# A change to a kernel

A Trainium2 kernel in raw Bass. Each change is traced through the code before it is run; then its result is given, and at the end why.

## The inputs

From the reference program:

~~~python
D_MODEL = 1024
BATCH = 1
SEQ = 256
DEPTH = 1
N_META = 16
NORM_EPS = 1e-6
HG_HEADS = 8
HG_DK = D_MODEL // HG_HEADS
HG_DV = D_MODEL // HG_HEADS
HG_WIDTH = HG_HEADS * HG_DK
HG_CHUNK = 16
MLA_HEADS = 8
QK_NOPE = 128
QK_ROPE = 64
V_HEAD = 128
Q_LORA = 256
KV_LORA = 256
ROPE_THETA = 10000.0
ATTN_BLOCK = 128
FFN_HIDDEN = ((8 * D_MODEL + 3 * 256 - 1) // (3 * 256)) * 256
IN_SIZES = (HG_WIDTH, HG_WIDTH, HG_WIDTH, HG_WIDTH,
            Q_LORA, KV_LORA, QK_ROPE,
            D_MODEL, D_MODEL)
IN_COLS = sum(IN_SIZES)
DEPTH_2 = 2
D_MIX = D_MODEL
D_CONV = D_MIX // 2
CONV_WIDTH = 31
N_HEADS = 8
HEAD_DIM = 64
D_ATTN = N_HEADS * HEAD_DIM
N_IDX_HEADS = 8
IDX_DIM = 64
TOPK_MAX = 256
Q_BLOCK = 64
POS_BLOCK = 128
LN_EPS = 1e-5
IDX_SCALE = IDX_DIM ** -0.5
IDX_W_SCALE = N_IDX_HEADS ** -0.5
DEEPNORM_ALPHA = (2.0 * DEPTH_2) ** 0.25
DEEPNORM_BETA = (8.0 * DEPTH_2) ** -0.25
D_IN = sum(IN_SIZES_2)
_drawn_inputs = setup_inputs
def setup_inputs(seed=0):
    out = dict(first_inputs(seed))
    for name, value in second_inputs(seed + 1).items():
        if name != "x":
            out[name + "_2"] = value
    return out
def setup_inputs(seed=0):
    import zlib
    import numpy as np
    out = dict(_drawn_inputs(seed))
    spreads = {}
    factors = {'b_gate': 6.228,
     'lb_logits': 2.87,
     'q_a_norm_g': 4.014,
     'kv_a_norm_g': 3.595,
     'ffn_post_g': 2.691,
     'conv_b_2': 8.0,
     'conv_ln_g_2': 8.0,
     'conv_ln_b_2': 8.0,
     'post_ln_g_2': 3.706,
     'post_ln_b_2': 4.009}
    for name, (base, spread) in spreads.items():
        noise = np.random.default_rng([zlib.crc32(name.encode()), seed]).standard_normal(out[name].shape)
        drawn = base * np.exp(spread * noise) if base else spread * noise
        out[name] = __import__('jax').numpy.asarray(drawn.astype(out[name].dtype))
    for name, factor in factors.items():
        out[name] = (out[name] * factor).astype(out[name].dtype)
    return out
~~~

## The kernel

This version passes the check below. Parts that the changes do not touch are left out, as marked.

~~~python
from contextlib import ExitStack
import numpy as np
import concourse.bass as bass
from concourse import mybir
F32 = mybir.dt.float32
F32R = mybir.dt.float32r
U32 = mybir.dt.uint32
ALU = mybir.AluOpType
ACT = mybir.ActivationFunctionType
P = 128
META = 16
SEQ = 256
L = META + SEQ
D = 1024
DC = D // P
# ... lines 16 to 19 left out
BIG = 3.0e38
# ... lines 21 to 23 left out
FFN = 2816
# ... lines 25 to 28 left out
DEPTH2 = 2
CONV_C = 512
CC = CONV_C // P
TAPS = 31
# ... lines 33 to 37 left out
ATT_SCALE = float(HD) ** -0.5
# ... lines 39 to 41 left out
CONST = {}
# ... lines 43 to 48 left out
def shape_constants():
    c = np.zeros((P, N_CONST), np.float32)
    def put(name, a):
        at, n = CONST[name]
        c[:a.shape[0], at:at + n] = a
    put("ident", np.eye(P, dtype=np.float32))
    rot = np.zeros((P, P), np.float32)
    for m in range(P):
        if m % 64 < 32:
            rot[m + 32, m] = -1.0
        else:
            rot[m - 32, m] = 1.0
    put("rot", rot)
    inv = (1.0 / (np.float32(10000.0) ** (np.arange(0, 64, 2, dtype=np.float32) / np.float32(64)))).astype(np.float32)
    ang = np.arange(L, dtype=np.float32)[None, :] * inv[np.arange(P) % 32][:, None]
    put("cos", np.cos(ang).astype(np.float32))
    put("sin", np.sin(ang).astype(np.float32))
    s, t = np.arange(P)[:, None], np.arange(P)[None, :]
    masks = [s == t]
    for lv in range(LEVELS):
        b = 1 << lv
        masks.append((s // (2 * b) == t // (2 * b)) & (s // b % 2 == 0) & (t // b % 2 == 1))
    put("level", np.concatenate(masks, 1).astype(np.float32))
    for name, first, rows in (("causal_m", 0, META), ("causal_0", META, P), ("causal_1", META + P, P)):
        n = CONST[name][1]
        mask = np.where(np.arange(n)[None, :] <= first + np.arange(rows)[:, None], 0.0, NEG).astype(np.float32)
        put(name, np.tile(mask, (P // rows, 1)))
    return c
VEC_LIST = [("mix_pre_g", 8), ("mix_post_g", 8), ("ffn_pre_g", 8), ("ffn_post_g", 8), ("b_gate", 16),
# ... lines 78 to 84 left out
N_VEC = _at
TAP_COL = [N_VEC, N_VEC + TAPS * CC]
N_COLS = N_VEC + 2 * TAPS * CC
# ... lines 88 to 100 left out
def pieces(item):
    if item.startswith("ffo"):
        return [(P, 0, 0, 6, P), (P, 6, 0, 5, P)]
    if item == "kpe":
        return [(2 * ROPE, 0, 0, DC, 2 * ROPE)]
    if item[2:] == "kw":
# ... lines 107 to 112 stand in the diff
DSA_TILES = 2 * HEADS
DSA_N = [DSA_TILES + 1, DSA_TILES]
DSA_LAG = 2
# ... lines 116 to 133 left out
TAPS_AT_GATE = {1: 18, 2: 23}
TAPS_AT_ROPE = [36, 40, 44, 48, 52]
TAPS_AT_IDX = {s: 52 + 5 * (s // 2 + 1) for s in range(1, 16, 2)}
def z_chunks(l, s):
# ... lines 138 to 148 stand in the diff
TURN_FILL = {2: (2,), 5: (3,)}
ORDER += [part("gate", 0), part("gate", 1)]
for _h in range(HEADS):
    ORDER += [part("gate", _c) for _c in TURN_FILL.get(_h, ())] + [("vT", _h)]
ORDER += LEVEL_FILL
# ... lines 154 to 168 left out
CHUNK = {c: i for i, c in enumerate(ORDER)}
# ... lines 170 to 179 left out
BANK = [_g % 2 for _g in range(len(ORDER))]
# ... lines 181 to 206 left out
def bass_blocks(nc, a, out):
    ctx = ExitStack()
    with ctx:
        def sb(name, shape, dt=F32):
            return ctx.enter_context(nc.sbuf_tensor(name, shape, dt))
        sems = {}
        def sem(name):
            if name not in sems:
                sems[name] = ctx.enter_context(nc.semaphore(name))
            return sems[name]
        ring = sb("ring", [P, SLOTS, ITEM_N])
        w_hi, w_lo = sb("w_hi", [P, PAIRS, PIECE_N], F32R), sb("w_lo", [P, PAIRS, PIECE_N], F32R)
        x_hi, x_lo = sb("x_hi", [P, DC, L], F32R), sb("x_lo", [P, DC, L], F32R)
        u_t = sb("u_t", [P, 4, L])
# ... lines 221 to 227 stand in the diff
        keep = sb("keep", [P, 2048])
        ZONE_A, ZONE_B = 10752, 13440
        zone_at = nc.sbuf_base
        zoneA = sb("zoneA", [P, ZONE_A])
        zoneB = sb("zoneB", [P, ZONE_B])
# ... lines 233 to 249 left out
        PS = ctx.enter_context(nc.psum_tensor("PS", [P, 8, 512], F32))
        def cst(name, rows=P):
            at, n = CONST[name]
            return const[0:rows, at:at + n]
        ident, rotm, cosT, sinT = cst("ident"), cst("rot"), cst("cos"), cst("sin")
# ... lines 255 to 257 left out
        lb, oml = small[:, 8:16], small[:, 16:24]
        lb_e0, lb_e1, lb_m = small[:, 24:32], small[:, 32:40], small[:, 40:48]
# ... lines 260 to 267 left out
        kn, kpe, kpr = z(HEADS, L), z(L), z(2, L)
# ... lines 269 to 321 left out
        x_tok = zoneB[:, 8992:8992 + 2 * D].rearrange("p (t d) -> p t d", t=2)
        m_tok = zoneB[:, 8992 + 2 * D:8992 + 4 * D].rearrange("p (t d) -> p t d", t=2)
        x_nrm = zoneB[:, 4224:4224 + 3 * D].rearrange("p (t d) -> p t d", t=3)
        x_sums, x_rs = small[:, 48:51], small[:, 52:55]
# ... lines 326 to 329 left out
        def piece_views(i):
            name, m = PIECES[i]
            width, row, col, rows, n = pieces(name)[m]
            src = slot(name)[:, row * width:(row + rows) * width].rearrange("p (k n) -> p k n", n=width)[:, :, col:col + n]
            return (src,) + tuple(w[:, i % PAIRS, 0:n * rows].rearrange("p (k n) -> p k n", n=n) for w in (w_hi, w_lo))
        def out_of_psum(eng, name, m=0):
            by, count = OUT[CHUNK[name, m]]
            eng.wait_ge(sem(by), count)
# ... lines 338 to 346 left out
        block = ctx.enter_context(nc.Block())
        @block.sync
# ... lines 349 to 355 stand in the diff
                if before in MLA_USED:
                    sp.wait_ge(sem("chunk_done"), CHUNK[MLA_USED[before]] + 1)
                elif before is not None:
                    sp.wait_ge(sem("w_lo"), SPLIT[before, len(pieces(before)) - 1] + 1)
# ... lines 360 to 363 left out
            def load(name, w, n):
                k = w.shape[1]
                free(name)
                full(name, sp.dma_start(slot(name)[:, 0:k * n].rearrange("p (k n) -> p k n", k=k), w))
            w_in = kview(a["w_in"][0])
            def load_cols(name, w, count, c0=0, first=0):
                for i in range(first, count):
# ... lines 371 to 379 stand in the diff
                dst = slot(name)[:, 0:DC * (n + 64)].rearrange("p (k n) -> p k n", k=DC)
                full(name, sp.dma_start(dst[:, :, 0:64], w[:, :, cols_:cols_ + 64]))
                full(name, sp.dma_start(dst[:, :, 64:64 + n], w[:, :, cols_:cols_ + n]))
            load_twice("kpe", w_in, ROPE, 4 * D + 512)
            load_cols("hg", w_in, 4)
# ... lines 385 to 394 left out
            for i in range(2 * FFN_ITEMS):
                c0 = i % 2 * FFN + i // 2 * 256
# ... lines 397 to 409 left out
            for half in range(2):
                for t in range(2):
                    out_of_psum(sp, "out", 2 * half + t)
                    cols_ = slice(half * 512, half * 512 + 512)
                    sp.dma_start(out[0, t * P:(t + 1) * P, cols_], out_tok[:, t, cols_]).then_inc(sem("stored"), 16)
            sp.wait_ge(sem("stored"), 4 * 16)
        @block.tensor
        def _(pe):
            mm = nc.tensor.matmul
            def bank_free(g):
                if BEFORE[g] is not None:
                    by, count = OUT[BEFORE[g]]
                    pe.wait_ge(sem(by), count)
            def done(ins):
                ins.then_inc(sem("chunk_done"), 1)
# ... lines 425 to 437 left out
            def chunk(name, m, x, t0=0, ready=None, free=None):
# ... lines 439 to 444 left out
                _, hi_w, lo_w = piece_views(SPLIT[name, m])
                hi_x, lo_x = x
                n = hi_x.shape[2] - t0
                rows = hi_w.shape[2]
# ... lines 449 to 454 left out
            def chunks_together(names, x, t0, ready, tail=2):
# ... lines 456 to 458 left out
                for name, m in names:
# ... lines 460 to 462 left out
                    _, hi_w, lo_w = piece_views(SPLIT[name, m])
# ... lines 464 to 488 left out
            def linear_norm(tag, chunks, n):
# ... lines 490 to 493 left out
                pe.wait_ge(sem(f"sq_{tag}"), DC)
                mm(PS[:, 2, 0:n], mean_of(D), sq[:, (DC - 1) % 2, 0:n], start=False, stop=True)\
# ... lines 496 to 505 stand in the diff
                nc.tensor.transpose(b[:, 0:META], x_nrm[0:META, 2, c * P:(c + 1) * P], ident[0:META, 0:META])
                for t in range(2):
                    last = nc.tensor.transpose(b[:, META + t * P:META + (t + 1) * P],
                                               x_nrm[:, t, c * P:(c + 1) * P], ident)
# ... lines 510 to 514 left out
            def turn_x(c):
# ... lines 516 to 519 left out
                for t in range(2):
                    last_ = nc.tensor.transpose(b[:, META + t * P:META + (t + 1) * P],
                                                x_tok[:, t, c * P:(c + 1) * P], ident)
                done(last_)
            for c in range(HEADS):
                chunk(*part("hg", c), X)
# ... lines 526 to 538 stand in the diff
                                           m_tok[0:META, 1, c * P:(c + 1) * P], ident[0:META, 0:META])
            done(last)
            wq = [slot(f"wqb{i}")[:, 0:2 * 768].rearrange("p (k h c) -> p k h c", k=2, h=4) for i in range(2)]
# ... lines 542 to 555 left out
            def rope(tag, i, src, bank):
                if i >= 2:
                    pe.wait_ge(sem(f"{tag}_roped"), i - 1)
                rows, n = src.shape
# ... lines 560 to 574 left out
            def attention_step(i, tag, steps, s_mm, o_mm, p_buf, pt_buf, probs, lag, o_banks):
# ... lines 576 to 581 left out
                if 0 <= j < n:
                    h, q0, nq, nk = steps[j]
                    pe.wait_ge(sem(f"{tag}_{probs}"), j + 1)
# ... lines 585 to 692 left out
            def ffo_chunk(c):
# ... lines 694 to 698 left out
                for q in range(4):
                    i0 = SPLIT[f"ffo{2 * c + q // 2}", q % 2]
                    split_ready(i0)
                    _, hi_w, lo_w = piece_views(i0)
# ... lines 703 to 712 left out
            for l in range(DEPTH2):
# ... lines 714 to 760 left out
                def dsa_attention(i):
                    A = f"{T}att"
                    if i < DSA_N[l]:
                        t, h, _, q0, nk = dsa_step(i)
# ... lines 765 to 775 left out
                    if 0 <= j < DSA_N[l]:
                        t, h, width, _, _ = dsa_step(j)
# ... lines 778 to 791 left out
                    if 0 <= j < DSA_TILES:
                        t, h, width, _, _ = dsa_step(j)
# ... lines 794 to 803 left out
                for s in range(DSA_N[l] + DSA_LAG + 1):
                    dsa_attention(s)
                    if s == CLN_STEP[l]:
                        pe.wait_ge(sem("acc_out"), 2 * l + 2)
                        pe.wait_ge(sem("first_taps"), CC)
# ... lines 809 to 846 left out
            for half in range(2):
                pe.wait_ge(sem("h_post"), DC * (DEPTH2 - 1) + 4 * half + 4)
                for t in range(2):
                    g = CHUNK["out", 2 * half + t]
                    bank_free(g)
                    for c in range(4):
                        last = nc.tensor.transpose(PS[:, BANK[g], c * P:(c + 1) * P],
                                                   hT[:, 4 * half + c, META + t * P:META + (t + 1) * P], ident)
                    done(last)
        @block.gpsimd
        def _(pool):
# ... lines 858 to 867 stand in the diff
                    lo_piece(i)
            def lo_x(tag, c, dst, src, hi_):
                pool.wait_ge(sem(f"hi_{tag}"), c + 1)
                sub(dst, src, hi_, ALU.subtract).then_inc(sem(f"lo_{tag}"), 1)
            def first_taps(l, c):
# ... lines 873 to 878 stand in the diff
                taps = meta_taps[c % 2]
                sub(taps, windows, w.to_broadcast([P, META, TAPS]), ALU.mult).then_inc(sem("first_tap"), 1)
                n = TAPS
# ... lines 882 to 887 left out
                bias = vec("conv_b_2", 4 * l + c).rearrange("p (t o) -> p t o", o=1).to_broadcast([P, META, 1])
                sub(acc[:, c, 0:META].rearrange("p (t o) -> p t o", o=1), taps[:, :, 0:1], bias, ALU.add)\
                    .then_inc(sem("first_taps"), 1)
# ... lines 891 to 897 stand in the diff
            lo_items("hg5", "mlo1")
            for h in range(HEADS):
# ... lines 900 to 950 left out
        def _(act):
            af = nc.scalar.activation
            def take(name, m, dst, f=ACT.Copy, rows=P, c0=0, n=L, view=None, count=True, ahead=True, **kw):
                g = CHUNK[name, m]
                act.wait_ge(sem("chunk_done"), g + 1)
                src = PS[0:rows, BANK[g], PS_AT[g] + c0:PS_AT[g] + c0 + n]
                ins = af(dst, view(src) if view else src, f, **kw)
                if count:
                    ins.then_inc(sem("chunk_out"), 1)
                    if g in ENDS and ahead:
                        round_piece(ENDS[g] + PAIRS)
            def round_after(name, m):
                g = CHUNK[name, m]
                act.wait_ge(sem("chunk_done"), g + 1)
                round_piece(ENDS[g] + PAIRS)
            def round_piece(i):
                if i < len(PIECES):
                    src, hi_w, _ = piece_views(i)
                    w_ready(act, PIECES[i][0])
                    af(hi_w, src, ACT.Copy).then_inc(sem("w_hi"), 1)
            def warm(f):
                act.wait_ge(sem("small"), 1)
                af(small[:, 4:5], small[:, 0:1], f)
            def split(tag, c, dst, src, ready):
                act.wait_ge(*ready)
                af(dst, src, ACT.Copy).then_inc(sem(f"hi_{tag}"), 1)
            def squares(tag, c, src, wait, n, added=False):
# ... lines 978 to 980 left out
                af(sq[:, c % 2, 0:n], src, ACT.Square).then_inc(sem(f"sq_{tag}"), 1)
            def std(tag, sums, bank, eps, dst, guard=None):
                act.wait_ge(sem(f"sum_{tag}"), sums)
                act.wait_ge(sem("small"), 1)
                if guard:
                    act.wait_ge(*guard)
# ... lines 987 to 1015 stand in the diff
            for tag, first in (("cq", 0), ("ckv", 2)):
                for c in range(2):
                    def ready():
                        out_of_psum(act, *part("c", first + c))
# ... lines 1020 to 1024 left out
                if tag == "cq":
                    take(*part("hg", 0), hq[:, 0, :])
                    take("start", 1, hT[:, 0, :])
# ... lines 1028 to 1036 stand in the diff
                take("wqb", HEADS + i, qpe[:, i, :], n=SEQ)
            for h in range(HEADS):
                take("wkvb", h, kn[:, h, :])
                if h == 0:
                    out_of_psum(act, *part("hg", HEADS - 1))
                af(hq[:, h, :], hq[:, h, :], ACT.Silu).then_inc(sem("q_silu"), 1)
                if h == 3 or h == 5:
                    round_piece(SPLIT[part("hg", HEADS + h // 5)])
            for x, (t0, n) in enumerate(KEY_CHUNKS):
                if n < P:
# ... lines 1047 to 1052 stand in the diff
                n = len(steps)
                def exp():
                    h, q0, nq, nk = steps[i]
# ... lines 1056 to 1064 left out
                if 0 <= j < n:
# ... lines 1066 to 1070 left out
                    af(pt_buf[:, j % 2, 0:width], PS[:, 4 + j % 2, 0:width], ACT.Copy).then_inc(sem(f"{tag}_pt_out"), 1)
                j = i - lag - 1
                if 0 <= j < n:
# ... lines 1074 to 1080 left out
                    else:
                        af(dst, PS[:, 6 + j % 2, 0:nq], ACT.Copy).then_inc(sem(f"{tag}_o_out"), 1)
                if i < n and late:
                    exp()
                if i < n and not late:
                    h, q0, nq, nk = steps[i]
                    act.wait_ge(sem(f"{tag}_inv"), i + 1)
                    af(p_buf[0:nq, i % (lag + 1), 0:nk], p_buf[0:nq, i % (lag + 1), 0:nk], ACT.Copy,
                       scale=r_buf[0:nq, i % 8, 1:2]).then_inc(sem(f"{tag}_probs"), 1)
# ... lines 1090 to 1128 left out
                act.wait_ge(sem("chunk_done"), g + 1)
# ... lines 1130 to 1148 left out
                        lambda: act.wait_ge(sem("chunk_done"), g + 1), SEQ, added=True)
# ... lines 1150 to 1155 left out
                af(x_hi[:, c, META:L], hT[:, c, META:L], ACT.Copy, scale=vec("ffn_pre_g", c)).then_inc(sem("hi_fpre"), 1)
# ... lines 1157 to 1177 left out
                        lambda: act.wait_ge(sem("chunk_done"), g + 1), SEQ, added=True)
# ... lines 1179 to 1182 left out
            for l in range(DEPTH2):
# ... lines 1184 to 1232 left out
                def dsa_attention(i):
                    A = f"{T}att"
                    j = i - DSA_LAG
                    if 0 <= j < DSA_N[l]:
                        width = dsa_step(j)[2]
                        act.wait_ge(sem(f"{A}_pt"), j + 1)
                        if j >= DSA_TILES:
                            af(meta_pt[0:META, :], PS[0:META, 4 + j % 2, 0:P], ACT.Copy).then_inc(sem(f"{A}_pt_out"), 1)
                        else:
                            if j >= 2:
                                act.wait_ge(sem(f"{A}_o"), j - 1)
                            af(at2_pt[:, j % 2, 0:width], PS[:, 4 + j % 2, 0:width], ACT.Copy).then_inc(sem(f"{A}_pt_out"), 1)
                    if i < DSA_N[l]:
# ... lines 1246 to 1249 left out
                        af(at2_p[:, i % (DSA_LAG + 1), 0:nk], at2_s[:, i % 2, 0:nk], ACT.Exp, scale=-1.0,
                           bias=at2_min[:, i:i + 1], accum_out=at2_sum[:, i:i + 1]).then_inc(sem(f"{A}_exp"), 1)
                for s in range(DSA_N[l] + DSA_LAG + 1):
                    dsa_attention(s)
                    if s == DSA_N[l] + DSA_LAG:
                        out_of_psum(act, *part(f"{T}za", 2))
                        af(szc[:, :, q_from:L], szc[:, :, q_from:L], ACT.Silu).then_inc(sem("z_gates"), 1)
                        for c in range(CC):
                            act.wait_ge(sem(f"{T}cln_scaled"), c + 1)
                            af(ycat[:, c, q_from:L], acc[:, c, q_from:L], ACT.Silu, scale=vec("conv_ln_g_2", 4 * l + c),
                               bias=vec("conv_ln_b_2", 4 * l + c)).then_inc(sem("c_silu"), 1)
                        af(sza[:, 0:3, q_from:L], sza[:, 0:3, q_from:L], ACT.Silu).then_inc(sem("z_gates"), 1)
# ... lines 1262 to 1267 left out
                    if s == CLN_STEP[l] + 2:
                        for c in range(CC):
                            act.wait_ge(sem(f"{T}cln_centred"), c + 1)
                            af(cln_sq[:, c, 0:n_q], acc[:, c, q_from:L], ACT.Square).then_inc(sem(f"sq_{T}cln"), 1)
                    if s == CLN_STEP[l] + 4:
                        std(f"{T}cln", 1, 7, eps_ln, nrm[:, 0, 0:n_q])
                act.wait_ge(sem("chunk_done"), CHUNK[f"{T}za1", 1] + 1)
# ... lines 1275 to 1278 left out
                for c in range(DC):
                    act.wait_ge(sem("pln_z"), pln(l, f"z{c}" if c else "d0"))
                    af(z_sq[:, c, q_from:L], zT[:, c, q_from:L], ACT.Square).then_inc(sem("pln_sq"), 1)
# ... lines 1282 to 1284 left out
                af(sq[:, 0, 0:n_q], PS[:, 5, 0:n_q], ACT.Square).then_inc(sem("pln_m2"), 1)
                round_after(*part(f"{T}wo", DC - 1))
                act.wait_ge(sem("pln_z"), pln(l, "var"))
                af(sq[:, 1, 0:n_q], sq[:, 1, 0:n_q], ACT.Sqrt, bias=eps_ln).then_inc(sem("std_pln"), 1)
                for c in range(DC):
                    act.wait_ge(sem("pln_z"), pln(l, f"b{c}"))
                    affine = dict(scale=1.0, bias=vec("post_ln_b_2", 8 * l + c))
                    af(hT[:, c, q_from:L], zT[:, c, q_from:L], ACT.Identity, **affine).then_inc(sem("h_post"), 1)
                    if l + 1 < DEPTH2:
                        af(x_hi[:, c, :], zT[:, c, :], ACT.Identity, **affine).then_inc(sem(f"hi_L{l + 1}h"), 1)
# ... lines 1295 to 1298 left out
        def _(dve):
            v = nc.vector
            order = [0]
            def link(ins):
                order[0] += 1
                ins.then_inc(sem("dve_order"), 1)
                dve.wait_ge(sem("dve_order"), order[0])
            for i, dim in enumerate(MEANS):
                v.memset(means[:, i, :], 1.0 / dim).then_inc(sem("means"), 1)
            v.memset(small[:, 0:1], EPS_RMS)
# ... lines 1309 to 1330 stand in the diff
                                       in1=x_hi[:, c, :], op0=ALU.mult, op1=ALU.subtract).then_inc(sem("lo_pre"), 1)
            l0 = cols[:, VEC["lb_logits"]:VEC["lb_logits"] + 8]
            l1 = cols[:, VEC["lb_logits"] + 8:VEC["lb_logits"] + 16]
            link(v.tensor_tensor(lb_m, l0, l1, ALU.max))
            v.tensor_tensor(lb_e0, l0, lb_m, ALU.subtract).then_inc(sem("lb_shift"), 1)
            v.tensor_tensor(lb_e1, l1, lb_m, ALU.subtract).then_inc(sem("lb_shift"), 1)
# ... lines 1337 to 1339 left out
            def add_squares(tag, total=nrm[:, 0, 0:SEQ], square=lambda c: sq[:, c % 2, 0:SEQ]):
                for c in range(1, DC - 1):
                    dve.wait_ge(sem(f"sq_{tag}"), c + 1)
                    if c > 1:
                        dve.wait_ge(sem(f"sum_{tag}"), c - 1)
# ... lines 1345 to 1355 stand in the diff
                    v.scalar_tensor_tensor(out=c_nrm[:, first + c, :], in0=c_raw[:, first + c, :],
                                           scalar=vec(name, c), in1=nrm[:, b, :],
                                           op0=ALU.mult, op1=ALU.mult).then_inc(sem("c_nrm"), 1)
            def rope(tag, i, src, dsts, t0, n, ta, bank):
                rows = src.shape[0]
# ... lines 1361 to 1363 left out
                v.tensor_tensor(rot_, rot_, sinT[0:rows, t0:t0 + n], ALU.mult).then_inc(sem(f"{tag}_rope_out"), 1)
                dve.wait_ge(sem(f"{tag}_rope_out"), i + 1)
                at = 0
                for dst in dsts:
                    r = slice(at, at + dst.shape[0])
# ... lines 1369 to 1375 stand in the diff
            dve.wait_ge(sem("mla_pads"), 1)
            rope("mla", 4, kpe, [kpr[0:HD, 0, :], kpr[HD:P, 1, :]], 0, L, rope_a, 6)
            def attention_step(i, tag, steps, scale, mask_of, s_buf, r_buf, lag):
                if i < len(steps):
# ... lines 1380 to 1383 left out
                    v.tensor_tensor_reduce(out=s_buf[0:nq, i % 2, 0:nk], in0=PS[0:nq, 2 + i % 2, 0:nk],
                                           in1=mask_of(q0, nq, nk), scale=-scale, scalar=BIG,
                                           op0=ALU.add, op1=ALU.min,
                                           accum_out=r_buf[0:nq, i % 8, 0:1]).then_inc(sem(f"{tag}_masked"), 1)
                j = i - lag
                if 0 <= j < len(steps):
# ... lines 1390 to 1395 stand in the diff
            for s in range(MLA_N):
                attention_step(s, "mla", MLA_STEPS, MLA_SCALE, lambda q0, nq, nk: cst(CAUSAL[q0])[0:nq, :], att_s, att_r, 0)
            dve.wait_ge(sem("mla_o"), MLA_N)
# ... lines 1399 to 1413 left out
            at = 0
# ... lines 1415 to 1421 left out
            for lv in range(LEVELS + 1):
                for half in range(2):
                    for b in range(2):
# ... lines 1425 to 1429 left out
                        if lv == 0:
                            v.tensor_tensor(dst, src, m, ALU.mult).then_inc(sem("level_masked"), 1)
# ... lines 1432 to 1464 left out
                    v.tensor_tensor(k_lo, k_lo, hi_, ALU.mult).then_inc(sem("level_ready"), 1)
            for h in range(HEADS):
                g = CHUNK["S", h]
                dve.wait_ge(sem("chunk_done"), g + 1)
                link(v.tensor_copy(S1[:, h, :], PS[:, BANK[g], 0:P]))
                v.scalar_tensor_tensor(out=S2[:, h, :], in0=S1[:, h, :], scalar=t128[:, h, 0:1],
                                       in1=PS[:, BANK[g], P:2 * P], op0=ALU.mult, op1=ALU.add).then_inc(sem("state"), 1)
# ... lines 1472 to 1475 left out
            for pair in range(HEADS // 2):
                rstd("hg", pair + 1, PS[:, 2 + pair, :])
                rs = PS[:, 2 + pair, :].rearrange("p (a b) -> p a b", a=2)
                for h in (0, 1):
                    ins = v.scalar_tensor_tensor(out=rs[:, h, :], in0=o_h[:, 2 * pair + h, :], scalar=vec("hg_norm_g", 0),
# ... lines 1481 to 1489 left out
            dve.wait_ge(sem("chunk_done"), CHUNK["mlo3", 1] + 1)
            for c in range(DC):
                g = CHUNK[part("hgo", c)]
                dve.wait_ge(sem("chunk_done"), g + 1)
                y = PS[:, BANK[g], 0:SEQ]
                link(v.tensor_tensor(y, y, gates[:, c, :], ALU.mult))
                v.tensor_tensor(ya[:, c, :], y, y_mla[:, c, :], ALU.add).then_inc(sem("gated"), 1)
            add_squares("post")
            rstd("post", 1, nrm[:, 0, 0:SEQ])
            def add_normed(name, gain, by, then=None):
                for c in range(DC + 1):
                    if c < DC:
# ... lines 1502 to 1504 left out
                        v.scalar_tensor_tensor(out=y, in0=y, scalar=vec(gain, c), in1=nrm[:, 0, 0:SEQ],
                                               op0=ALU.mult, op1=ALU.mult).then_inc(sem("dve_order"), 1)
                    if c:
# ... lines 1508 to 1510 left out
                        v.tensor_tensor(hT[:, c - 1, META:L], hT[:, c - 1, META:L], y, ALU.add).then_inc(sem(by), 1)
# ... lines 1512 to 1518 left out
                    v.scalar_tensor_tensor(out=x_lo[:, c, META:L], in0=hT[:, c, META:L], scalar=vec("ffn_pre_g", c),
                                           in1=x_hi[:, c, META:L], op0=ALU.mult, op1=ALU.subtract)\
# ... lines 1521 to 1524 left out
            def scaled(j, up_):
                g = CHUNK[ffi_chunk(j, up_)]
                y = PS[:, BANK[g], 0:SEQ]
                dve.wait_ge(sem("chunk_done"), g + 1)
                return y, v.tensor_tensor(y, y, nrm[:, 1, 0:SEQ], ALU.mult)
            for j in range(0, FC, 2):
                for i in (j, j + 1):
                    scaled(i, 0)[1].then_inc(sem("f_gate"), 1)
                for i in (j, j + 1):
                    y, ins = scaled(i, 1)
                    link(ins)
                    out_of_psum(dve, *ffi_chunk(i, 0))
                    v.tensor_tensor(hid[:, i % 4, :], hid[:, i % 4, :], y, ALU.mult).then_inc(sem("gated"), 1)
                    dve.wait_ge(sem("gated"), OUT[CHUNK[ffi_chunk(i, 1)]][1])
# ... lines 1539 to 1545 stand in the diff
            for l in range(DEPTH2):
                T = f"L{l}"
                q_from = 0 if l == 0 else META
                n_all = L - q_from
                def taps(first, last):
                    for i in range(first, last):
# ... lines 1552 to 1554 left out
                            ins = v.tensor_scalar(total, upad[:, c, META:L], w, vec("conv_b_2", 4 * l + c), ALU.mult, ALU.add)
                        else:
                            dve.wait_ge(sem(f"{T}tap"), i - 1)
                            ins = v.scalar_tensor_tensor(out=total, in0=upad[:, c, META + j:j + L], scalar=w, in1=total,
                                                         op0=ALU.mult, op1=ALU.add)
                        ins.then_inc(sem(f"{T}tap"), 1)
                def gate_u(c):
                    out_of_psum(dve, *part(f"{T}g", c))
                    g = CHUNK[part(f"{T}a", c)]
                    dve.wait_ge(sem("chunk_done"), g + 1)
# ... lines 1565 to 1567 left out
                at = 0
                for c in range(CC):
                    gate_u(c)
                    if c in TAPS_AT_GATE:
                        taps(at, TAPS_AT_GATE[c])
                        at = TAPS_AT_GATE[c]
                for i in range(5):
                    taps(at, TAPS_AT_ROPE[i])
                    at = TAPS_AT_ROPE[i]
# ... lines 1577 to 1583 left out
                for s in range(16):
# ... lines 1585 to 1590 left out
                    v.scalar_tensor_tensor(out=total if h < HEADS - 1 else score[:, t, 0:nk], in0=relu[:, s % 2, 0:nk],
                                           scalar=idx_w[:, t, h:h + 1], in1=cst(CAUSAL[q0]) if h == 0 else total,
                                           op0=ALU.mult, op1=ALU.add).then_inc(sem("score"), 1)
                    if s in TAPS_AT_IDX:
                        taps(at, TAPS_AT_IDX[s])
                        at = TAPS_AT_IDX[s]
# ... lines 1597 to 1625 left out
                def scale(tag, count, src):
# ... lines 1627 to 1637 left out
                for s in range(DSA_N[l] + DSA_LAG + 1):
                    A = f"{T}att"
                    if s < DSA_N[l]:
                        t, h, _, _, nk = dsa_step(s)
# ... lines 1642 to 1644 left out
                        v.tensor_tensor_reduce(out=at2_s[:, s % 2, 0:nk], in0=PS[:, 2 + s % 2, 0:nk],
                                               in1=sel[:, t, 0:nk] if s < DSA_TILES else cst("causal_m"),
                                               scale=-ATT_SCALE, scalar=BIG, op0=ALU.add, op1=ALU.min,
                                               accum_out=at2_min[:, s:s + 1]).then_inc(sem(f"{A}_masked"), 1)
# ... lines 1649 to 1666 left out
                for c in range(CC):
                    dve.wait_ge(sem("c_silu"), CC * l + c + 1)
# ... lines 1669 to 1672 left out
                for c in range(CC):
                    dve.wait_ge(sem("o_turned"), 4 * l + c + 1)
                    v.tensor_tensor(ycat[:, CC + c, q_from:L], PS[:, TURN_BANKS[c], q_from:L], sza[:, c, q_from:L],
                                    ALU.mult).then_inc(sem("y"), 1)
# ... lines 1677 to 1690 left out
                def shifted(c):
                    dve.wait_ge(sem("chunk_done"), CHUNK[part(f"{T}wo", c)] + 1)
# ... lines 1693 to 1695 left out
                dve.wait_ge(sem("chunk_done"), CHUNK[part(f"{T}wo", 0)] + 1)
# ... lines 1697 to 1722 left out
                    step(f"b{c}", v.scalar_tensor_tensor(out=z[c], in0=z[c], scalar=vec("post_ln_g_2", 8 * l + c), in1=inv,
                                                         op0=ALU.mult, op1=ALU.mult))
# ... lines 1725 to 1730 left out
                step("rec", v.reciprocal(inv, var))
                after("rec")
                for c in range(DC):
                    normed_row(c)
# ... lines 1735 to 1744 stand in the diff
    from concourse import mybir as _mybir
# ... lines 1746 to 1753 stand in the diff
    bass_blocks(nc, args, out)
    r = _run(nc, [arrays], core_ids=[0])
    return r.results[0]["out"]
~~~

## The check

Each version is built for the chip and then run in the instruction-level simulator with its race detector on. The run must end, and the outputs must be finite and agree with the reference within bounds. A version can fail by a data race, a semaphore race, a deadlock, NaN or inf, wrong values, a read of memory that it has not written, or a refusal by the build. The simulator fills memory that was never written with NaN and refuses most reads of bytes that still belong to an earlier tile.

## Change 1, to the kernel above

~~~diff
--- before.py
+++ after.py
@@ -107,6 +107,7 @@
         return [(HD + HEADS, 0, 0, DC, HD + HEADS)]
     return [(2 * P, 0, 0, DC, P), (2 * P, 0, P, DC, P)]
 PAIRS, PIECE_N = 4, DC * P
+BY_DVE = 2
 PIECES = [(n, m) for n, _ in STREAM if not n.startswith(("wqb", "wkvb")) for m in range(len(pieces(n)))]
 SPLIT = {x: i for i, x in enumerate(PIECES)}
 MLA_N = 2 * HEADS
@@ -138,11 +139,10 @@
     n = DSA_N[l] + DSA_LAG + 1
     m = 8 - Z_EARLY
     return [("zc" if z < 4 else "za", z % 4) for z in range(Z_EARLY + s * m // n, Z_EARLY + (s + 1) * m // n)]
-ORDER = [("start", 0)]
-ORDER += [(n, i) for n, k in (("c0", 2), ("c1", 2), ("kpe", 1)) for i in range(k)]
+ORDER = [(n, i) for n, k in (("c0", 2), ("c1", 2), ("kpe", 1)) for i in range(k)]
 for _c in range(HEADS):
     ORDER += [part("hg", _c), ("start", 1 + _c)]
-ORDER += [("start", i) for i in range(1 + DC, 4 + DC)]
+ORDER += [("start", DC + 1)]
 ORDER += [(n, i) for n, k in (("wqb", 12), ("wkvb", 14)) for i in range(k)]
 ORDER += [part("hg", c) for c in range(HEADS, 3 * HEADS)]
 LEVEL_FILL = [part("gate", c) for c in range(4, 16)] + [part("hg", c) for c in range(24, 28)]
@@ -221,7 +221,7 @@
         const = sb("const", [P, N_CONST])
         MEANS = (D, LORA, P, CONV_C)
         means = sb("means", [P, len(MEANS), P])
-        vec_rows = sb("vec_rows", [P, 3, P])
+        meta_rows = sb("meta_rows", [P, P])
         cols = sb("cols", [P, N_COLS])
         small = sb("small", [P, 64])
         hT = sb("hT", [P, DC, L])
@@ -349,7 +349,6 @@
         def _(sp):
             x2 = a["x"][0].rearrange("(t p) d -> p t d", p=P)
             sp.dma_start(x_tok[:, 0, :], x2[:, 0, :]).then_inc(sem("x0_in"), 16)
-            sp.dma_start(m_tok[0:META, 0, :], a["meta_tokens"]).then_inc(sem("m_in"), 16)
             sp.dma_start(const[:, 0:2 * P], a["constants"][:, 0:2 * P]).then_inc(sem("const_in"), 16)
             def free(name):
                 before = PREV[name]
@@ -371,9 +370,7 @@
                     load(f"{name}{i}", w[:, :, c0 + i * 256:c0 + (i + 1) * 256], 256)
             load_cols("c", w_in, 2, 4 * D)
             sp.dma_start(m_tok[0:META, 1, :], a["meta_tokens_2"]).then_inc(sem("late_in"), 16)
-            for l in range(DEPTH2):
-                sp.dma_start(vec_rows[0:TAPS * CC, 1 + l, :],
-                             a["conv_w_2"][l].rearrange("j (c p) -> (j c) p", p=P)).then_inc(sem("late_in"), 16)
+            sp.dma_start(cols[:, N_VEC:N_COLS], a["columns"][:, N_VEC:N_COLS]).then_inc(sem("late_in"), 16)
             sp.dma_start(const[:, 2 * P:N_CONST], a["constants"][:, 2 * P:N_CONST]).then_inc(sem("late_in"), 16)
             def load_twice(name, w, n, cols_):
                 free(name)
@@ -496,10 +493,9 @@
                     .then_inc(sem(f"sum_{tag}"), 1)
             X = (x_hi, x_lo)
             pe.wait_ge(sem("const_in"), 16)
-            pe.wait_ge(sem("vec_in"), 16 * len(VEC_LIST))
-            done(nc.tensor.transpose(PS[:, 0, 0:N_VEC], vec_rows[0:N_VEC, 0, :], ident[0:N_VEC, 0:N_VEC]))
-            pe.wait_ge(sem("x_nrm"), 3)
             for c in range(DC):
+                if c % 4 == 0:
+                    pe.wait_ge(sem(f"x_nrm{c // 4}"), 3)
                 if c >= 4:
                     pe.wait_ge(sem("lo_pre"), c - 3)
                 b = PS[:, 4 + c % 4, :]
@@ -526,13 +522,8 @@
                 if c < 2:
                     norm_sum(("cq", "ckv")[c], 2, 2 + c, L, LORA)
                 turn_x(c)
-            pe.wait_ge(sem("late_in"), 64)
-            for l in range(DEPTH2):
-                g = CHUNK["start", DC + 1 + l]
-                bank_free(g)
-                done(nc.tensor.transpose(PS[:, BANK[g], 0:TAPS * CC], vec_rows[0:TAPS * CC, 1 + l, :],
-                                         ident[0:TAPS * CC, 0:TAPS * CC]))
-            g = CHUNK["start", DC + 3]
+            pe.wait_ge(sem("late_in"), 48)
+            g = CHUNK["start", DC + 1]
             bank_free(g)
             for c in range(DC):
                 last = nc.tensor.transpose(PS[:, BANK[g], c * META:(c + 1) * META],
@@ -858,10 +849,10 @@
             sub = nc.gpsimd.tensor_tensor
             def lo_piece(i):
                 src, hi_w, lo_w = piece_views(i)
-                if i < PAIRS:
+                if i < BY_DVE:
                     pool.wait_ge(sem("first_w_hi"), i + 1)
                 else:
-                    pool.wait_ge(sem("w_hi"), i - PAIRS + 1)
+                    pool.wait_ge(sem("w_hi"), i - BY_DVE + 1)
                 sub(lo_w, src, hi_w, ALU.subtract).then_inc(sem("w_lo"), 1)
             def lo_items(first, last):
                 for i in range(SPLIT[first, 0], SPLIT[last, len(pieces(last)) - 1] + 1):
@@ -873,6 +864,7 @@
                 u = upad[:, c, 0:META + TAPS - 1]
                 windows = bass.AP(tensor=u.tensor, offset=u.offset, ap=[u.ap[0], [1, META], [1, TAPS]])
                 w = cols[:, TAP_COL[l]:TAP_COL[l] + CC * TAPS].rearrange("p (o j c) -> p o j c", o=1, c=CC)[:, :, :, c]
+                pool.wait_ge(sem("late_in"), 48)
                 out_of_psum(pool, f"L{l}a{c // 2}", c % 2)
                 if c >= 2:
                     pool.wait_ge(sem("first_taps"), c - 1)
@@ -891,7 +883,7 @@
             nc.gpsimd.memset(kpr[:, :, :], 0.0).then_inc(sem("mla_pads"), 1)
             lo_items("c0", "c1")
             lo_items("kpe", "hg4")
-            pool.wait_ge(sem("chunk_done"), CHUNK["start", DC + 3] + 1)
+            pool.wait_ge(sem("chunk_done"), CHUNK["start", DC + 1] + 1)
             nc.gpsimd.memset(att_p[:, 0, META + P:2 * P], 0.0)
             nc.gpsimd.memset(att_p[:, 1, L:3 * P], 0.0)
             nc.gpsimd.memset(vM[:, 2, :], 0.0).then_inc(sem("mla_pads"), 1)
@@ -987,29 +979,26 @@
                 af(dst, PS[:, bank, 0:dst.shape[1]], ACT.Sqrt, bias=eps).then_inc(sem(f"std_{tag}"), 1)
             x2 = a["x"][0].rearrange("(t p) d -> p t d", p=P)
             act.dma_start(x_tok[:, 1, :], x2[:, 1, :]).then_inc(sem("x1_in"), 16)
-            at = 0
-            for name, n in VEC_LIST:
-                v = a[name]
-                v = v.rearrange("a b -> (a b)") if len(v.shape) == 2 else v
-                act.dma_start(vec_rows[at:at + n, 0, :], v.rearrange("(c p) -> c p", p=P)).then_inc(sem("vec_in"), 16)
-                at += n
+            act.dma_start(m_tok[0:META, 0, :], a["meta_tokens"]).then_inc(sem("m_in"), 16)
+            act.dma_start(cols[:, 0:N_VEC], a["columns"][:, 0:N_VEC]).then_inc(sem("cols_in"), 16)
             act.wait_ge(sem("small"), 1)
             warm(ACT.Sqrt)
             act.wait_ge(sem("x0_in"), 16)
             af(x_nrm[:, 0, :], x_tok[:, 0, :], ACT.Square, accum_out=x_sums[:, 0:1]).then_inc(sem("x_sums"), 1)
+            act.wait_ge(sem("m_in"), 16)
+            af(x_nrm[0:META, 2, :], m_tok[0:META, 0, :], ACT.Square, accum_out=x_sums[0:META, 2:3]).then_inc(sem("x_sums"), 1)
             act.wait_ge(sem("x_sums"), 3)
             af(x_rs, x_sums, ACT.Sqrt, scale=1.0 / D, bias=eps_rms).then_inc(sem("x_std"), 1)
             act.wait_ge(sem("x_inv"), 1)
-            af(x_nrm[:, 0, :], x_tok[:, 0, :], ACT.Copy, scale=x_rs[:, 0:1]).then_inc(sem("x_nrm"), 1)
-            take("start", 0, cols[:, 0:N_VEC], n=N_VEC)
-            out_of_psum(act, "start", 0)
+            for half in range(2):
+                cols_ = slice(512 * half, 512 * half + 512)
+                af(x_nrm[:, 0, cols_], x_tok[:, 0, cols_], ACT.Copy, scale=x_rs[:, 0:1]).then_inc(sem(f"x_nrm{half}"), 1)
+            act.wait_ge(sem("cols_in"), 16)
             for c in range(DC):
                 act.wait_ge(sem("x_turned"), c + 1)
                 af(x_hi[:, c, :], PS[:, 4 + c % 4, 0:L], ACT.Copy, scale=vec("mix_pre_g", c)).then_inc(sem("hi_pre"), 1)
-            act.wait_ge(sem("lb_shift"), 2)
-            af(lb_e0, lb_e0, ACT.Exp).then_inc(sem("lb_exp"), 1)
-            af(lb_e1, lb_e1, ACT.Exp).then_inc(sem("lb_exp"), 1)
-            warm(ACT.Sqrt)
+            for i in range(BY_DVE, PAIRS):
+                round_piece(i)
             for i in range(4):
                 take(*part("c", i), c_raw[:, i, :])
             take("kpe", 0, kpe)
@@ -1028,9 +1017,7 @@
             for c in range(1, HEADS):
                 take(*part("hg", c), hq[:, c, :], ahead=c < 4)
                 take("start", 1 + c, hT[:, c, :])
-            for l in range(DEPTH2):
-                take("start", DC + 1 + l, cols[:, TAP_COL[l]:TAP_COL[l] + TAPS * CC], n=TAPS * CC)
-            take("start", DC + 3, vec_rows[:, 0, :], n=P)
+            take("start", DC + 1, meta_rows[:, :], n=P)
             for h in range(HEADS):
                 take("wqb", h, qn[:, h, :], n=SEQ)
             for i in range(4):
@@ -1047,6 +1034,9 @@
                     act.wait_ge(sem("mla_pads"), 2)
                 for half in range(2):
                     take("wkvb", HEADS + 2 * x + half, vM[0:n, x, half * 512:half * 512 + 512], rows=n, n=512)
+            act.wait_ge(sem("lb_shift"), 2)
+            af(lb_e0, lb_e0, ACT.Exp).then_inc(sem("lb_exp"), 1)
+            af(lb_e1, lb_e1, ACT.Exp).then_inc(sem("lb_exp"), 1)
             for c in range(HEADS + 2, HEADS + 4):
                 round_piece(SPLIT[part("hg", c)])
             def attention_step(i, tag, steps, s_buf, p_buf, pt_buf, r_buf, o_of, lag, late):
@@ -1309,22 +1299,25 @@
             v.memset(x_sums, 1.0)
             v.memset(small[:, 1:2], EPS_LN).then_inc(sem("small"), 1)
             dve.wait_ge(sem("small"), 1)
-            dve.wait_ge(sem("m_in"), 16)
             dve.wait_ge(sem("x1_in"), 16)
-            for t, rows, x in ((2, META, m_tok[0:META, 0, :]), (1, P, x_tok[:, 1, :])):
-                v.tensor_tensor_reduce(out=x_nrm[0:rows, t, :], in0=x, in1=x, scale=1.0, scalar=0.0, op0=ALU.mult,
-                                       op1=ALU.add, accum_out=x_sums[0:rows, t:t + 1]).then_inc(sem("x_sums"), 1)
+            x = x_tok[:, 1, :]
+            v.tensor_tensor_reduce(out=x_nrm[:, 1, :], in0=x, in1=x, scale=1.0, scalar=0.0, op0=ALU.mult,
+                                   op1=ALU.add, accum_out=x_sums[:, 1:2]).then_inc(sem("x_sums"), 1)
             dve.wait_ge(sem("x_std"), 1)
             v.reciprocal(x_rs, x_rs).then_inc(sem("x_inv"), 1)
             dve.wait_ge(sem("x_inv"), 1)
             dve.wait_ge(sem("x_sums"), 3)
-            for t, rows, x in ((2, META, m_tok[0:META, 0, :]), (1, P, x_tok[:, 1, :])):
-                v.tensor_scalar(x_nrm[0:rows, t, :], x, x_rs[0:rows, t:t + 1], None, ALU.mult).then_inc(sem("x_nrm"), 1)
-            for i in range(PAIRS):
+            dve.wait_ge(sem("m_in"), 16)
+            for half in range(2):
+                cols_ = slice(512 * half, 512 * half + 512)
+                for t, rows, x in ((1, P, x_tok[:, 1, cols_]), (2, META, m_tok[0:META, 0, cols_])):
+                    v.tensor_scalar(x_nrm[0:rows, t, cols_], x, x_rs[0:rows, t:t + 1], None, ALU.mult)\
+                        .then_inc(sem(f"x_nrm{half}"), 1)
+            for i in range(BY_DVE):
                 src, hi_w, _ = piece_views(i)
                 w_ready(dve, PIECES[i][0])
                 v.tensor_copy(hi_w, src).then_inc(sem("first_w_hi"), 1)
-            out_of_psum(dve, "start", 0)
+            dve.wait_ge(sem("cols_in"), 16)
             for c in range(DC):
                 dve.wait_ge(sem("hi_pre"), c + 1)
                 v.scalar_tensor_tensor(out=x_lo[:, c, :], in0=PS[:, 4 + c % 4, 0:L], scalar=vec("mix_pre_g", c),
@@ -1345,11 +1338,6 @@
                     v.tensor_tensor(total, total if c > 1 else square(0), square(c), ALU.add).then_inc(sem(f"sum_{tag}"), 1)
             def split(tag, dst, src):
                 v.tensor_copy(dst, src).then_inc(sem(f"hi_{tag}"), 1)
-            dve.wait_ge(sem("lb_exp"), 2)
-            link(v.tensor_tensor(lb_m, lb_e0, lb_e1, ALU.add))
-            link(v.reciprocal(lb_m, lb_m))
-            link(v.tensor_tensor(lb, lb_e0, lb_m, ALU.mult))
-            link(v.tensor_scalar(oml, lb, -1.0, 1.0, ALU.mult, ALU.add))
             for tag, b, first, name in (("cq", 0, 0, "q_a_norm_g"), ("ckv", 1, 2, "kv_a_norm_g")):
                 rstd(tag, 1, nrm[:, b, :])
                 for c in range(2):
@@ -1369,7 +1357,7 @@
                     ins = v.tensor_tensor(dst, ta[r, i % 2, 0:n], PS[r, bank + i % 2, 0:n], ALU.add)
                     at += dst.shape[0]
                 ins.then_inc(sem(f"{tag}_roped"), 1)
-            dve.wait_ge(sem("late_in"), 64)
+            dve.wait_ge(sem("late_in"), 48)
             out_of_psum(dve, "wqb", 11)
             for i in range(4):
                 rope("mla", i, qpe[:, i, :], [qpe[:, i, :]], META, SEQ, rope_a, 6)
@@ -1390,6 +1378,11 @@
                     nq = steps[j][2]
                     dve.wait_ge(sem(f"{tag}_exp"), j + 1)
                     v.reciprocal(r_buf[0:nq, j % 8, 1:2], r_buf[0:nq, j % 8, 1:2]).then_inc(sem(f"{tag}_inv"), 1)
+            dve.wait_ge(sem("lb_exp"), 2)
+            link(v.tensor_tensor(lb_m, lb_e0, lb_e1, ALU.add))
+            link(v.reciprocal(lb_m, lb_m))
+            link(v.tensor_tensor(lb, lb_e0, lb_m, ALU.mult))
+            link(v.tensor_scalar(oml, lb, -1.0, 1.0, ALU.mult, ALU.add))
             def forget(h):
                 v.tensor_scalar(hf[:, h, :], hf[:, h, :], oml[:, h:h + 1], lb[:, h:h + 1], ALU.mult, ALU.add)\
                     .then_inc(sem("f_ready"), 1)
@@ -1539,7 +1532,7 @@
                     split("hid", hid_hi[:, i, :], hid[:, i % 4, :])
             add_squares("fpost")
             rstd("fpost", 1, nrm[:, 0, 0:SEQ])
-            link(v.tensor_copy(hT[:, :, 0:META], vec_rows[:, 0, :].rearrange("p (c t) -> p c t", c=DC)))
+            link(v.tensor_copy(hT[:, :, 0:META], meta_rows[:, :].rearrange("p (c t) -> p c t", c=DC)))
             add_normed(lambda c: ("ffo", c), "ffn_post_g", "h_ready")
             v.memset(upad[:, :, 0:TAPS - 1], 0.0)
             v.memset(top8[:, :, :], NEG)
@@ -1735,10 +1728,11 @@
                     if c + 2 < DC:
                         centred(c + 2)
                 assert steps == PLN_DVE
-_INS = ["x", "meta_tokens", "w_in", "b_gate", "lb_logits", "hg_norm_g", "w_hg_o", "q_a_norm_g", "w_q_b",
-        "kv_a_norm_g", "w_kv_b", "w_mla_o", "w_out", "mix_pre_g", "mix_post_g", "ffn_pre_g", "ffn_post_g",
-        "w_ffn_in", "w_ffn_out", "meta_tokens_2", "w_in_2", "conv_w_2", "conv_b_2", "conv_ln_g_2",
-        "conv_ln_b_2", "w_out_2", "post_ln_g_2", "post_ln_b_2"]
+_INS = ["x", "meta_tokens", "w_in", "w_hg_o", "w_q_b", "w_kv_b", "w_mla_o", "w_out", "w_ffn_in", "w_ffn_out",
+        "meta_tokens_2", "w_in_2", "w_out_2", "post_ln_g_2", "post_ln_b_2"]
+def columns_of(inputs):
+    rows = [np.asarray(inputs[name]).reshape(-1, P) for name, _ in VEC_LIST]
+    return np.ascontiguousarray(np.concatenate(rows + [np.asarray(inputs["conv_w_2"]).reshape(-1, P)]).T)
 def kernel(**inputs):
     import numpy as _np
     import concourse.bacc as _bacc
@@ -1746,8 +1740,9 @@
     from concourse.bass_utils import run_bass_kernel_spmd as _run
     nc = _bacc.Bacc("TRN2", target_bir_lowering=False, num_devices=1)
     arrays, args = {}, {}
-    for name in _INS + ["constants"]:
-        arr = shape_constants() if name == "constants" else _np.ascontiguousarray(inputs[name])
+    for name in _INS + ["constants", "columns"]:
+        arr = shape_constants() if name == "constants" else columns_of(inputs) if name == "columns" \
+            else _np.ascontiguousarray(inputs[name])
         arrays[f"in_{name}"] = arr
         args[name] = nc.dram_tensor(f"in_{name}", arr.shape, _mybir.dt.from_np(arr.dtype), kind="ExternalInput").ap()
     out = nc.dram_tensor("out", (1, SEQ, D), F32, kind="ExternalOutput").ap()
~~~

### Trace

**Step 1. Hunks in order.**
- `BY_DVE = 2` is new, next to `PAIRS = 4`.
- ORDER drops ("start", 0) and ends the start group at ("start", 9). It is three entries shorter.
- `vec_rows [P,3,P]` becomes `meta_rows [P,P]`.
- SP: the `m_in` load leaves. Two `late_in` loads of conv rows become one load into `cols[:, N_VEC:N_COLS]`.
- PE: three vector transposes leave, and `x_nrm` splits into `x_nrm0/1`. The `late_in` wait goes from 64 to 48.
- Pool: `lo_piece` uses BY_DVE, `first_taps` waits `late_in`, and a `chunk_done` target is renamed.
- ACT: loads `m_in` and `cols_in`, squares the meta rows, normalises in halves, rounds pieces 2 and 3. The lb exps move later.
- DVE: fewer sums, halves, two pieces. The lb chain moves, `late_in` is 48, and `meta_rows` is read.
- Host: `columns_of` and a shorter `_INS`.

**Step 2. Start-up sums.** `x_sums` must reach 3. ACT gives 2 (x_tok tile 0, meta) and DVE gives 1 (tile 1). ACT writes `x_sums[0:META, 2:3]`, which DVE earlier memset to 1.0. Could the memset land late? ACT passes `act.wait_ge(sem("small"), 1)`, and that increment sits on a DVE memset issued after it. VectorE is strict FIFO and starts a held instruction once the pipe empties, but the skill makes no visibility promise for un-semaphored same-engine data. The increment is on the later instruction's completion and is the order used for column 0 as well. Rows 16 to 127 of column 2 keep 1.0, so the [128,3] square root reads only written values.

**Step 3. x_nrm writers.** ACT's Square fills `x_nrm[0:META, 2, :]`, and DVE then writes that tile with `tensor_scalar`. Is this an unordered WAW? DVE holds at `dve.wait_ge(sem("x_sums"), 3)`, which needs both ACT squares complete. ACT's own Square then Copy of tile 0 has `x_sums` 3 and `x_inv` between them. The scale `x_rs` is protected by `x_inv` on both engines. m_tok is read by DVE after `m_in` 16 and by ACT after its own `m_in` wait.

**Step 4. Halves.** For half 0, DVE increments `x_nrm0` twice (t=1, t=2) and ACT once: total 3. Half 1 is the same on `x_nrm1`. PE at c=0 waits `x_nrm0` 3 and reads columns 0..511 through c=3 (384..511). At c=4 it waits `x_nrm1` 3, and c=7 reads 896..1023. The total is the only value waited for, so no mix of increments passes early.

**Step 5. Piece rounding.** PIECES 0..3 are c0/0, c0/1, c1/0, c1/1. DVE rounds 0 and 1 (`first_w_hi` 1, 2). ACT rounds 2 and 3 after the x_hi loop (`w_hi` 1, 2), then `take(c,0)` rounds ENDS+4 = piece 4 (`w_hi` 3). Pool: piece 0 waits `first_w_hi` 1, piece 2 waits `w_hi` 1, piece 3 waits 2, piece 4 waits 4-2+1 = 3. Later pieces follow the same shift of two. Slots 2 and 3 have no earlier user, and piece 4 reuses slot 0 only after `chunk_done` of c0/0. `split_ready` on PE is in left-out lines. Pool's `w_lo` increment follows the matching hi, but which semaphore PE uses is not printed.

**Step 6. A cycle here?** ACT's x_hi loop needs `x_turned`. PE at c=4 needs `lo_pre` 1, and DVE's x_lo loop needs only `hi_pre`, `cols_in` and pieces 0 and 1. ACT reaches round_piece(2) after all eight x_hi, and it needs only the c1 load, already issued by SP. The first PE chunk needs pool's low part of piece 0. No edge returns.

**Step 7. Vector columns.** Writers are now two DMAs into disjoint columns. ACT waits `cols_in` 16 before `vec("mix_pre_g")`, and DVE waits it before x_lo and the lb logits. Pool reads conv taps and `vec("conv_b_2")` without a `cols_in` wait: a race? It waits `late_in` 48 for the taps, and `out_of_psum(pool, "L{l}a..")` waits on an evacuation by an engine that has already passed `cols_in`. DVE reads taps after its own `late_in` 48. PE reads no columns.

**Step 8. late_in.** Three DMAs at 16 each: meta_tokens_2, tap columns, constants. That gives 48. The skill's DMA page warns that in-flight DMAs on a shared semaphore can satisfy a partial count; 48 is the full sum, so every load has landed. All printed waits read 48.

**Step 9. Column values.** The removed code put row `(j c)` of layer l at `TAP_COL[l] + j*4 + c`. `conv_w_2` as (2,31,512) reshaped to (-1,128) gives row l*124 + j*4 + c, and `TAP_COL[1] = N_VEC + 124`. There are 248 rows, so the width equals N_COLS. The vectors are concatenated in VEC_LIST order, as the old `at` loop did. The transpose makes [128, N_COLS], and plain fp32 loads suit HWDGE.

**Step 10. Chunk order.** ACT takes c0..3, kpe, then hg c / start 1+c through start 8, then start 9, matching ORDER. PE issues turn_x for 1..8 and then start DC+1 = 9. The removed take and transpose at start 0 leave together, so `chunk_done` and `chunk_out` each fall by one there. The length falls by an odd 3 in total, so later chunks swap banks 0 and 1. Printed users reach them through `BANK[g]` and `BEFORE[g]`; printed fixed banks are 2 to 7. Any parity exception in the left-out lines cannot be checked.

**Step 11. meta_rows.** `take("start", 9, meta_rows, n=128)` writes 8*16 columns. DVE reads all of it in `link(v.tensor_copy(hT[:, :, 0:META], ...))` after many later chunk waits. Pool's `att_p` and `vM` memsets over zone memory wait for CHUNK start 9, the last m_tok reader. SBUF falls by 1024 bytes per partition.

**Step 12. The lb chain.** DVE writes lb_e0/e1 (`lb_shift` 2), ACT exps them after the wkvb takes, and DVE waits `lb_exp` 2 before its attention loop. Could ACT's wkvb takes wait on DVE attention? They need PE chunks and pads, and the DVE work feeding those precedes the wait. ACT's attention exps come after, and DVE's `masked` work follows the lb chain, so the chain goes forward. `forget`, the reader of lb and oml, is defined below it. `link` counts at build time in the new order, and each link waits for its own increment.

The removed `lb_shift` wait also ordered ACT after DVE's x_lo reads. ACT's next take needs c0/0, which needs the DVE x_lo products through PE, so that order survives.

**Step 13. Weighing.** No printed line gives a fault. The riskiest new access is Pool's read of DMA-written tap columns, closed by `pool.wait_ge(sem("late_in"), 48)`. Next is the `w_hi` renumbering, closed by `i - BY_DVE + 1` matching ACT's order. What remains open is the unseen `split_ready` and the bank parity. The forecast is that the version passes.

Verdict before the run: it passes the check (chance of passing: 84 in 100).

### Result

The version passed the check. It also gave the right result on a Trainium2 chip.

## Why change 1 passed

A near version failed with a semaphore race:

~~~text
SemaphoreRace: PE (I-318) waits for semaphore $110 x_nrm >= 3, which can be met by Activation (I-8348) (incremented it to 1), Activation (I-8349) (incremented it to 2), DVE (I-10264) (incremented it to 3) and also by DVE (I-10264) (incremented it to 3), DVE (I-10265) (incremented it to 4), DVE (I-10266) (incremented it to 5), DVE (I-10267) (incremented it to 6): on hardware the wait may pass after either.
~~~

From that version to this one:

~~~diff
--- before.py
+++ after.py
@@ -496,5 +496,5 @@
             for c in range(DC):
                 if c % 4 == 0:
-                    pe.wait_ge(sem("x_nrm"), 3 * (c // 4) + 3)
+                    pe.wait_ge(sem(f"x_nrm{c // 4}"), 3)
                 if c >= 4:
                     pe.wait_ge(sem("lo_pre"), c - 3)
@@ -993,5 +993,5 @@
             for half in range(2):
                 cols_ = slice(512 * half, 512 * half + 512)
-                af(x_nrm[:, 0, cols_], x_tok[:, 0, cols_], ACT.Copy, scale=x_rs[:, 0:1]).then_inc(sem("x_nrm"), 1)
+                af(x_nrm[:, 0, cols_], x_tok[:, 0, cols_], ACT.Copy, scale=x_rs[:, 0:1]).then_inc(sem(f"x_nrm{half}"), 1)
             act.wait_ge(sem("cols_in"), 16)
             for c in range(DC):
@@ -1313,5 +1313,5 @@
                 for t, rows, x in ((1, P, x_tok[:, 1, cols_]), (2, META, m_tok[0:META, 0, cols_])):
                     v.tensor_scalar(x_nrm[0:rows, t, cols_], x, x_rs[0:rows, t:t + 1], None, ALU.mult)\
-                        .then_inc(sem("x_nrm"), 1)
+                        .then_inc(sem(f"x_nrm{half}"), 1)
             for i in range(BY_DVE):
                 src, hi_w, _ = piece_views(i)
~~~

The easiest place to break was the hand-over of `x_nrm` to PE in halves, because two engines fill each half.

The near version counted all six increments on one semaphore, and PE waited for 3 before c=0. Its message shows that count reachable with two Activation increments (I-8348, I-8349) and one from DVE (I-10264). Both Activation halves of tile 0 could then be counted while DVE had finished only one write. By the printed loop order that write is tile 1, half 0. The meta rows of half 0, which PE transposes at c=0, would still be missing. The message also lists the later DVE increments, up to 6, as able to meet the wait.

Here `.then_inc(sem(f"x_nrm{half}"), 1)` on both engines splits the count. Each semaphore receives exactly three increments, one from ACT and two from DVE. `pe.wait_ge(sem(f"x_nrm{c // 4}"), 3)` therefore asks for the full total, and no mix of increments can stand in for a missing one. Half 0 covers columns 0 to 511, read at c=0 to 3; half 1 covers the rest, read at c=4 to 7.

The message shows the rule at work: a wait for a count races with an increment that it did not count when that increment can stand in for one that it counted and is ordered neither after the wait nor after the increments that it counted. The simulator run and the chip run of this version both passed. A chip run of the near version: not run.

The trace in hindsight. The forecast was right. Step 4 decided it: three increments per half, and "The total is the only value waited for".

Recounted: `x_sums` 2+1=3; `late_in` 3×16=48; taps 31×4=124 per layer, 248 in all; ORDER shorter by 3; SBUF down 1536−512=1024 bytes per partition.

Step 5 left `split_ready` open and step 10 left bank parity exceptions open, both on left-out lines. Step 7 relied on an unnamed evacuating engine having passed `cols_in`. The pass shows that none of these failed in this version, without showing the lines themselves.

To carry over. When a write is split into parts that several engines signal, list every increment on the semaphore the reader waits for, and check that the awaited count is reachable only when all writes of that part are done; a separate semaphore per part, awaited at its full total, met this here.
